# Adaptive-norm block: bidirectional delta rule, gated recurrence, output projection, feed-forward

A Trainium2 kernel in Tile, and a series of changes to it. Each change is traced through the code, then its result is given.

Weight pieces come from `wp` by DMA, are cut into F32R high and low parts, and each `mm3g` product is three matmuls per chunk accumulated in one PSUM bank. `dense_stream` walks `ORDER_DENSE`, applies the gates and stages results in DRAM, while the gram, solve, levels, gdn and hgrn work runs as generators resumed when `due[n] <= pe.us`. Within each `tc.manual_schedule` region the PE program keeps the order in which the code emits it; the other engines are scheduled by tracked dependences and by tag slots in the pools `wk`, `wh`, `hp` and `ps`. The `ada` pieces of s = 4 to 11 are scaled and, four to a sum, added by the vector engine into a `pT` tile, which `ada_flush()` transposes and reduces into four columns of `mod`; `gains()` turns `mod` into rows in `g_d`. After the streams, `norm` outputs have been merged by gates, and a second phase does the output projection, residuals and the inner network.

## The inputs

The reference program's inputs, by name, type and shape:

~~~text
x: float32 [1, 512, 1024]
c: float32 [1, 1024]
ctx: float32 [1, 256, 1024]
c_ctx: float32 [1024]
w_ada: float32 [1, 1024, 6144]
b_ada: float32 [1, 6144]
norm_g: float32 [1, 4, 1024]
w_in: float32 [1, 1024, 11296]
conv_w: float32 [1, 3, 3, 3072]
gdn_a_log: float32 [1, 2, 8]
gdn_dt_bias: float32 [1, 2, 8]
gdn_norm_w: float32 [1, 128]
hgrn_lb_logits: float32 [2, 2, 1024]
hgrn_norm_w: float32 [1, 128]
w_branch_a: float32 [1, 1024, 1024]
w_branch_b: float32 [1, 1024, 1024]
w_out: float32 [1, 1024, 1024]
w_mlp_in: float32 [1, 1024, 4096]
w_mlp_out: float32 [1, 4096, 1024]
~~~

## The kernel

This version passes the check below. Parts that the changes do not touch are left out, as marked.

~~~python
from contextlib import ExitStack
from itertools import chain, cycle
import numpy as np
import concourse.bacc as bacc
import concourse.bass as bass
import concourse.tile as tile
from concourse import mybir
from concourse.bass_utils import run_bass_kernel_spmd
F32 = mybir.dt.float32
F32R = mybir.dt.float32r
BF16 = mybir.dt.bfloat16
U8 = mybir.dt.uint8
AF = mybir.ActivationFunctionType
ALU = mybir.AluOpType
AP = bass.AP
PSUM = bass.MemoryType.PSUM
DRAM = bass.MemoryType.DRAM
P = 128
NK = 8
TL, TC = 512, 256
T = TL + TC
NB, NBL = 6, 4
NH = 8
EPS = 1e-6
LEVELS = (1, 2, 4, 8, 16, 32, 64)
OQ, OK_, OV, OGA, OA, OF, OQB, OI, OGB, OMG = 0, 1024, 2048, 3072, 4096, 4128, 6176, 7200, 8224, 9248
ORDER_DENSE = [('k', 0), ('f0', 0), ('qb', 0), ('gb', 0), ('k', 2), ('k', 1), ('k', 4), ('k', 3), ('k', 5), ('f1', 1), ('f0', 1), ('ib', 0), ('f1', 0), ('k', 6), ('k', 7), ('q', 0), ('qb', 1), ('v', 0), ('gb', 2), ('gb', 1), ('ga', 0), ('q', 1), ('f1', 2), ('f0', 2), ('v', 1), ('qb', 2), ('ga', 1), ('f0', 3), ('f1', 3), ('qb', 3), ('v', 2), ('q', 2), ('ib', 1), ('ga', 2), ('gb', 3), ('f0', 4), ('ada', 4, 0), ('qb', 4), ('ada', 4, 1), ('q', 3), ('f1', 5), ('ib', 2), ('f0', 5), ('ada', 4, 2), ('v', 3), ('gb', 4), ('f1', 4), ('ada', 4, 3), ('ga', 3), ('ada', 5, 0), ('qb', 5), ('ada', 5, 1), ('q', 4), ('ada', 5, 2), ('gb', 5), ('ada', 5, 3), ('f0', 6), ('ada', 6, 0), ('v', 4), ('f1', 6), ('ada', 6, 1), ('ga', 4), ('ada', 6, 2), ('qb', 6), ('ib', 3), ('ada', 6, 3), ('q', 5), ('ada', 7, 0), ('gb', 6), ('ada', 7, 1), ('f0', 7), ('f1', 7), ('ada', 7, 2), ('v', 5), ('ada', 7, 3), ('qb', 7), ('ada', 8, 0), ('ga', 5), ('q', 7), ('gb', 7), ('q', 6), ('ada', 8, 1), ('v', 6), ('ada', 8, 2), ('ga', 6), ('ada', 8, 3), ('v', 7), ('mg', 0), ('ada', 9, 0), ('ga', 7), ('ada', 9, 1), ('mg', 1), ('ada', 9, 2), ('mg', 2), ('ada', 9, 3), ('mg', 4), ('ada', 10, 0), ('mg', 3), ('ada', 10, 1), ('mg', 6), ('ada', 10, 2), ('mg', 12), ('mg', 7), ('mg', 5), ('ada', 10, 3), ('mg', 8), ('mg', 10), ('mg', 13), ('mg', 11), ('ada', 11, 0), ('mg', 9), ('ada', 11, 1), ('mg', 15), ('ada', 11, 2), ('mg', 14), ('ada', 11, 3)]
DELAY = {'c0': 0.74, 'g': 1.9, 'l': 2.31, 's': 0.75, 'gtr': 1.49, 'gpp': 1.49, 'gr': 1.98, 'gw': 2.9, 'gs': 1.2, 'gfin': 2.82, 'ltr': 1.32, 'lgm': 2.35, 'l32': 2.22, 'ln': 2.64, 'l64': 2.33, 'lx': 1.58, 'htr0': 6.56, 'htr': 1.14, 'hd': 0.75, 'hl': 3.66, 'hk': 0.82, 'hs': 2.24, 'ho': 0.7, 'hc': 2.91, 'hfin': 1.57, 'an': 1.79, 'bn': 4.37, 'n0': 16.4, 'fin': 2.0, 'l0': 16.0, 'lab': 0.26, 'lg': 28.07, 'lk': 8.0, 'l16': 2.2, 'ln16': 2.6, 'lv0': 12.0, 'lv': 2.29, 'g0': 5.16, 'g1': 0.93, 'gld': 6.81, 'h0': 6.0, 's0': 13.21, 'hd+': 0.7, 'hl+': 3.59, 'hk+': 0.66, 'hs+': 2.02, 'ho+': 0.75, 'hc+': 2.91, 'hfin+': 0.75, 'l32+': 2.22, 'ln+': 2.64, 'l64+': 2.3, 'lx+': 1.74}
ADA_AT = [2, 5]
WHOLE = [[4, 5, 6, 7], [0, 1, 2, 3, 4], [], []]
LAG, GAP, LAST = [0, 0, 1, 1], [0, 0, 0, 0], 0
XDVE, FDVE = (0, 1), (0, 1, 6, 7)
HPRI = 600
PARAMS = ("LAST",)
SETS = ("POOL_LO",)
POOL_LO = [('qb', 3), ('q', 1), ('q', 2), ('qb', 5), ('mg', 6), ('k', 0), ('ga', 0), ('mg', 8), ('k', 7), ('v', 7), ('v', 1), ('ga', 4), ('v', 5), ('v', 4), ('k', 5), ('k', 2), ('f0', 6), ('ga', 2), ('f1', 4), ('qb', 2), ('ga', 7), ('gb', 6), ('m1', 20), ('m1', 8), ('m1', 6), ('m1', 12), ('mg', 15), ('m2', 1, 0, 2), ('m2', 1, 0, 1), ('gb', 3), ('wb', 2), ('ib', 1, 0), ('m2', 0, 0, 4), ('m1', 13), ('mg', 14), ('m2', 1, 1, 3), ('wa', 5), ('m1', 21), ('q', 4), ('q', 3), ('m1', 9), ('m1', 30), ('m1', 1), ('m1', 19), ('m2', 0, 0, 6), ('m2', 1, 1, 2), ('v', 3), ('m2', 0, 1, 3), ('m2', 1, 1, 0), ('qb', 7), ('m2', 1, 1, 5), ('m1', 31), ('mg', 9)]
URGENT, TOP = 600, 1200
NSPLIT = 4
def uses():
    names = [("ada", s, j) for s in range(4) for j in range(4)]
    for n in ORDER_DENSE:
        names += [n + (0,), n + (1,)] if n[0] == "ib" else [n]
    names += [("wb", c) for c in range(NK)] + [("wa", c) for c in range(NK)]
    names += [("wo", k) for k in range(NK)]
    names += [("m1", c) for c in range(NSPLIT)] * 2 + [("m1", c) for c in range(NSPLIT, 16)]
    names += [("m2", 0, ch, p) for ch in range(2) for p in range(8)]
    names += [("m1", c) for c in range(16, 32)]
    names += [("m2", 1, ch, p) for ch in range(2) for p in range(8)]
    return names
def ada_tiles(s):
    return [2 * s, 2 * s + 1, 8 + 2 * s, 9 + 2 * s] if s < 4 else list(range(4 * s, 4 * s + 4))
PIECES = {n: i for i, n in enumerate(dict.fromkeys(uses()))}
def colpiece(w, c0):
    return w[:, c0 : c0 + P].reshape(NK, P, P).transpose(1, 0, 2).reshape(P, NK * P)
def pack_weights(d):
    w_in, ada = d["w_in"][0], d["w_ada"][0]
    out = np.empty((len(PIECES), P, NK * P), np.float32)
    offs = {"k": OK_, "q": OQ, "v": OV, "ga": OGA, "f0": OF, "f1": OF + 1024, "qb": OQB, "ib": OI, "gb": OGB, "mg": OMG}
# ... lines 59 to 76 left out
V_NORM, V_BADA, V_CONV, V_COND, V_GW, V_HW, V_LB = 0, 32, 80, 296, 312, 313, 314
NVEC = 346
# ... lines 79 to 88 left out
C_ID, C_TF, C_TB = range(3)
C_NF, C_NB, C_M16, C_M32, C_S, C_D, C_UP, C_LO, C_O16, C_O32, C_O64, C_LV = range(12)
NCONST = 3
NMASK = C_LV + len(LEVELS)
# ... lines 93 to 126 left out
def sub(t, off, dims):
    return AP(t.tensor, t.offset + off, [list(t.ap[0])] + [list(x) for x in dims])
class Timed:
    def __init__(self, pe):
        self.pe, self.engine, self.us = pe, pe.engine, 0.0
    def matmul(self, out, lhsT, rhs, **kw):
        n = 1
        for c in rhs.shape[1:]:
            n *= c
        self.us += (n if rhs.dtype == F32R and n >= 256 else 4 * n) / 2370
        return self.pe.matmul(out, lhsT, rhs, **kw)
    def transpose(self, out, x, m):
        self.us += 0.11
        return self.pe.transpose(out, x, m)
def block(ctx: ExitStack, tc, xT, ctxT, x, wp, wab, vec, consts, small, alog, dtb, out, dbg=None):
# ... lines 142 to 144 left out
    cp = ctx.enter_context(tc.tile_pool(name="cp", bufs=1))
    wpool = ctx.enter_context(tc.tile_pool(name="wpool", bufs=2))
    ps = ctx.enter_context(tc.tile_pool(name="ps", bufs=1, space=PSUM))
    dr = ctx.enter_context(tc.tile_pool(name="dr", bufs=1, space=DRAM))
    def bank(tag, bufs, name, n=512, p=P):
        return ps.tile([p, n], F32, tag=tag, bufs=bufs, name=name)
    def dn(name):
        return bank("d", 2, name)
    def hb(name):
        return bank("h", 2, name)
    lbs = cycle(("l", "v"))
    def lb(name):
        return bank(next(lbs), 1, name)
    def gb(name):
        return bank("g", 1, name)
    def dump(name, t):
        if name in dbg:
            sp.dma_start(dbg[name], t)
    vt = cp.tile([P, NVEC], F32, name="vt")
    with tc.high_priority(offset=3 * TOP):
        sp.dma_start(vt, vec)
    smt = cp.tile([64, 34], F32, name="smt")
    K = cp.tile([P, NCONST, P], F32, name="K")
    M = cp.tile([P, C_LV, P], BF16, name="M")
    MP = cp.tile([P, len(LEVELS), P], U8, name="MP")
    ident = K[:, C_ID, :]
    ones = cp.tile([P, P], F32, name="ones")
    dve.memset(ones, 1.0)
    colw = cp.tile([P, 1], F32, name="colw")
    dve.memset(colw, 1.0 / P)
    colr = cp.tile([P, 1], F32R, name="colr")
    act.copy(colr, colw)
    epst = cp.tile([P, 1], F32, name="epst")
    dve.memset(epst, EPS)
    hp = ctx.enter_context(tc.tile_pool(name="hp", bufs=1, side="right", reuse_waits="tile"))
    def parts(pool_, tags, dt, name, n=512, bufs=1):
        v = []
        for tag, m in tags:
            t = pool_.tile([P, m, n], dt, tag=tag, bufs=bufs if isinstance(bufs, int) else bufs.get(tag, 1), name=name)
            v += [t[:, i, :] for i in range(m)]
        return v
# ... lines 186 to 188 left out
    wh = hctx.enter_context(tc.tile_pool(name="wh", bufs=1, side="right", reuse_waits="tile"))
    wk = wctx.enter_context(tc.tile_pool(name="wk", bufs=1, reuse_waits="tile"))
    def stage(name, shape=(P, T)):
        return wk.tile(list(shape), F32, tag="st", bufs=4, name=name)
    xs = []
    with tc.high_priority(offset=3 * TOP):
        for tag, n in (("T1", 2), ("kFB", 2), ("X0", 1), ("X1", 1), ("kT", 1), ("kt", 1)):
            t = (wh if n == 2 else wk).tile([P, n, T], F32, tag=tag, bufs=2 if tag[0] == "X" else 1, name="xs")
# ... lines 197 to 200 left out
    def later():
        return tc.high_priority(offset=-URGENT)
    def bc(m, n):
        return m.unsqueeze(1).broadcast_to([P, n, P])
    def percol(s, w=P):
        return s.unsqueeze(2).broadcast_to([P, s.shape[1], w])
    queue, loaded, ready = [n for n in uses() if n[0] != "ada"], [], []
    RES = [("wo", k) for k in range(2, NK)]
    p2s = []
    def load():
        if queue:
            n = queue.pop(0)
            raw = wpool.tile([P, NK * P], F32, tag="wraw", bufs=2, name="wraw")
            sp.dma_start(raw, wp[PIECES[n]])
            loaded.append((n, raw))
    def cut(eng=dve):
        if loaded and (p2s or loaded[0][0] not in RES):
            n, raw = loaded.pop(0)
            if n in RES:
                hi, lo = (p2s[0].tile([P, NK * P], F32R, tag=f"u{2 * n[1] + i - 4}", bufs=1, name="wres") for i in range(2))
            elif n in ORDER_DENSE[2:4]:
                hi, lo = (q.tile([P, NK * P], F32R, tag=t, bufs=1, name=t) for q, t in (((wk, "pA"), (wk, "alo")) if n == ORDER_DENSE[2] else ((wh, "qBF"), (wh, "hk"))))
            else:
                hi = wpool.tile([P, NK * P], F32R, tag="whi", bufs=2, name="whi")
                lo = wpool.tile([P, NK * P], F32R, tag="wlo", bufs=2, name="wlo")
# ... lines 226 to 229 left out
            load()
    def weights(n, ahead=True):
        if not ready:
            if not loaded:
# ... lines 234 to 241 left out
    def split(x, hi, lo, eng=None):
        act.copy(hi, x)
        (eng or dve).tensor_tensor(lo, x, hi.bitcast(F32), ALU.subtract)
    def mm3g(out, wh, wl, xh, xl, c0, c1, start=True, stop=True, nk=NK):
        for k in range(nk):
            ks = slice(k * P, k * P + P)
            pe.matmul(out, wh[:, ks], xh[k][:, c0:c1], start=start and k == 0, stop=False)
            pe.matmul(out, wh[:, ks], xl[k][:, c0:c1], start=False, stop=False)
            pe.matmul(out, wl[:, ks], xh[k][:, c0:c1], start=False, stop=stop and k == nk - 1)
            yield
    def mm3(*a, **kw):
        for _ in mm3g(*a, **kw):
            pass
    cond = vt[:, V_COND : V_COND + 16]
    sc_ = cp.tile([P, 16], F32, name="sc_")
    cst = cp.tile([P, NK, 4], F32R, name="cst")
# ... lines 258 to 263 left out
    cstw = cp.tile([P, NK, 4], F32, name="cstw")
    dve.memset(cstw, 0.0)
    dve.tensor_copy(cstw[:, :, 0:2], sc3)
    mod = cp.tile([P, 48, 2], F32, name="mod")
    def ada_end(s, rs, pt):
        for c in range(4):
            pe.matmul(pt[:, 2 * c : 2 * c + 2], rs[:, c * P : c * P + P], smt[:4, 32:34], start=True, stop=True)
        pt3 = pt[:, :8].rearrange("p (a b) -> p a b", a=4)
        for j in (0, 2):
            c = ada_tiles(s)[j]
            dve.tensor_tensor(mod[:, c : c + 2, :], pt3[:, j : j + 2, :], percol(vt[:, V_BADA + c : V_BADA + c + 2], 2), ALU.add)
    ada_raw, ada_sum = [], [None, None]
    ada_tags = cycle(("alo", "pA"))
    ada_queue = [n for n in ORDER_DENSE if n[0] == "ada"]
    def ada_load():
        if ada_queue:
            t = wk.tile([P, NK * P], F32, tag=next(ada_tags), bufs=1, name="ada")
            sp.dma_start(t, wp[PIECES[ada_queue.pop(0)]])
            ada_raw.append(t)
    def ada(s, j):
        if not ada_raw:
            ada_load()
            ada_load()
        raw = ada_raw.pop(0)
        if j == 0:
            ada_sum[0] = wk.tile([P, 512], F32, tag="pT", bufs=1, name="asum")
        t = ada_sum[0]
        for kk in range(2):
            c = sc_[:, 4 * j + 2 * kk : 4 * j + 2 * kk + 1]
            if j + kk == 0:
                dve.tensor_scalar(t, raw[:, :512], c, None, ALU.mult)
            else:
                dve.scalar_tensor_tensor(t, raw[:, kk * 512 : kk * 512 + 512], c, t, ALU.mult, ALU.add)
        ada_load()
        if j == 3:
            ada_sum[1] = s
    def ada_flush():
        if ada_sum[1] is None:
            return
        c = 4 * ada_sum[1]
        ada_sum[1] = None
        pt = dn("adat")
        for i in range(4):
            pe.transpose(pt[:, i * P : i * P + P], ada_sum[0][:, i * P : i * P + P], ident)
        with tc.high_priority(offset=TOP):
            m = mod[:, c : c + 4, 0]
            dve.tensor_reduce(m, pt.rearrange("p (a b) -> p a b", a=4), mybir.AxisListType.X, ALU.add)
            dve.tensor_tensor(m, m, vt[:, V_BADA + c : V_BADA + c + 4], ALU.add)
    def run(g):
        while True:
            try:
                next(g)
            except StopIteration as e:
                return e.value
    st_l, st_c = hb("st_l"), hb("st_c")
    sq2 = wh.tile([P, 2, T], F32, tag="hk", bufs=1, name="sq")
    rstd = wk.tile([P, T], F32, tag="vs", bufs=1, name="rstd")
    gsc = cp.tile([P, NK, 2], F32, name="gsc")
    sp.dma_start(smt, small)
    def halves():
        for p, tag in cycle(((wk, "at0"), (wk, "at1"), (wk, "qg0"), (wk, "qg1"), (wk, "qT"), (wh, "qh"), (wh, "khat"), (wh, "khat"))):
            yield p.tile([P, 512], F32, tag=tag, bufs=2 if tag == "khat" else 1, name="araw")
    raws = halves()
    his, los = cycle(("At", "vT", "X0", "X1")), cycle(((wh, "hv"), (wk, "sg"), (wh, "hA"), (wk, "pT")))
    rstd = wk.tile([P, T], F32, tag="vs", bufs=1, name="rstd")
    def squares():
# ... lines 330 to 336 left out
        for t, c in ((st_l, slice(0, TL)), (st_c[:, :TC], slice(TL, T))):
            act.activation(rstd[:, c], t, AF.Sqrt, bias=epst, scale=1.0 / 1024)
            dve.reciprocal(rstd[:, c], rstd[:, c])
    def scale(k):
        (dve if k in XDVE else pool).tensor_tensor(xs[k], xs[k], rstd, ALU.mult)
    def modulate(s):
        row = lb("adarow")
        for k in range(NK):
# ... lines 345 to 348 left out
            else:
                hi = wk.tile([P, 512], F32R, tag=(t := next(his)), bufs=2 if t[0] == "X" else 1, name="ahi")
                act.copy(hi, raw)
                p, t = next(los)
                lo = p.tile([P, 512], F32R, tag=t, bufs=1, name="alo")
# ... lines 354 to 366 left out
        for k in range(2 * s, 2 * s + 2):
            full = wk.tile([P, T], F32, tag=f"d{k % 2}", bufs=1, name="full")
# ... lines 369 to 374 left out
    ab = cp.tile([P, 32], F32, name="ab")
    beta, la, g_, t1, t2, t3 = (cp.tile(N96, F32, name=x) for x in ("beta", "la", "g_", "t1", "t2", "t3"))
    ngg, neg, kds, dto = (cp.tile(N96, F32, name=x) for x in ("ngg", "neg", "kds", "dto"))
    grow = dr.tile([2, 96 * P], F32, name="grow")
    def strengths():
        wabt = wk.tile([P, NK * 32], F32, tag="d0", bufs=1, name="wabt")
        sp.dma_start(wabt, wab)
        wabs = wk.tile([P, NK, 64], F32R, tag="vs", bufs=1, name="wabs")
# ... lines 383 to 392 left out
        zab = wk.tile([64, T], F32, tag="d1", bufs=1, name="zab")
# ... lines 394 to 403 left out
        def rep(s):
            return s.unsqueeze(1).broadcast_to([P, NB, 16])
# ... lines 406 to 434 left out
        act.activation(dto, pt3, AF.Exp)
        dve.tensor_tensor(kds, pt3, g_, ALU.subtract)
        act.activation(kds, kds, AF.Exp)
        pgr = lb("pgr")
        gp = t2.rearrange("p n c -> p (n c)")
        dve.tensor_copy(gp.rearrange("p (c n) -> p c n", n=NB), g_.rearrange("p n c -> p c n"))
        pe.transpose(pgr[:96, :P], gp, ident)
        rows_ = wk.tile([96, 2, P], F32, tag="At", bufs=1, name="rows_")
# ... lines 443 to 447 left out
    sD = cp.tile([P, NH, 2, NB], F32, name="sD")
    sK = cp.tile([P, NH, 2, NB], F32, name="sK")
    ssq = cp.tile([P, NH, NB], F32, name="ssq")
    skn = cp.tile([P, NH, NB], F32, name="skn")
    def load_grow(t, h, d, nb, e):
        sp.dma_start(t[:, :nb, :].rearrange("p n c -> p (n c)"), AP(grow.tensor, grow.offset + (e * 16 + d * 8 + h) * NB * P, [[0, P], [1, nb * P]]))
    NZ = 2
    zp = [wk.tile([P, 10, 66], F32, tag=f"zp{i}", bufs=1, name=f"zp{i}") for i in range(NZ)]
    zc = [wk.tile([P, 258], F32, name=f"zc{i}") for i in range(NZ)]
    yz = wk.tile([P, 3, P], F32, name="yz")
    for t in zp + zc + [yz]:
        pool.memset(t, 0.0)
    cnt = [0]
    def conv(eng, a, b, ti, dst, dst_t=None):
# ... lines 462 to 468 left out
        def rest():
# ... lines 470 to 487 left out
            sg = wk.tile([P, T], F32, tag="sg", bufs=1, name="sg")
# ... lines 489 to 495 left out
            tr = wk.tile([P, T], F32, tag="vT", bufs=1, name="tr")
# ... lines 497 to 501 left out
    kT_d = dr.tile([NH, P, T], F32, name="kT_d")
    kt_d, vt_d = (dr.tile([NH, T, P], F32, name=x) for x in ("kt_d", "vt_d"))
    D_d = dr.tile([NH, 2, P, NBL, P], F32, name="D_d")
    At_d = dr.tile([NH, NB, P, P], F32, name="At_d")
    W_d = dr.tile([4, 96, 256], F32, name="W_d")
    z_d = dr.tile([16, P, TL], F32, name="z_d")
    gs_d = dr.tile([16, P, TL], F32, name="gs_d")
    q_d = dr.tile([NH, P, TL], F32, name="q_d")
    qb_d = dr.tile([NH, P, TL], F32, name="qb_d")
    f_d, k_d = (dr.tile([NH, 2, P, T], F32, name=x) for x in ("f_d", "k_d"))
    iv_d = dr.tile([NH, P, T], F32, name="iv_d")
    mg_d = dr.tile([16, P, TL], F32, name="mg_d")
    ms_d = dr.tile([16, TL], F32, name="ms_d")
    fa_d = dr.tile([16, TL], F32, name="fa_d")
    g_d = dr.tile([4, 1024], F32, name="g_d")
    def six(t):
        return t.rearrange("p (n c) -> p n c", n=NB)
    def decay(h, d, nb, t):
        pool.tensor_tensor(t[:, :nb, :], t[:, :nb, :], bc(M[:, C_NF + d, :], nb), ALU.add)
        for n in range(nb):
            act.activation(t[:, n, :], t[:, n, :], AF.Exp, bias=ngg[:, n, d * 8 + h : d * 8 + h + 1])
    def gram(h):
        kT = wk.tile([P, T], F32, tag="gT", bufs=1, name="kTg")
        sp.dma_start(kT, kT_d[h])
        kt = wk.tile([P, T], F32, tag="gt", bufs=1, name="ktg")
        sp.dma_start(six(kt), kt_d[h].rearrange("(n p) c -> p n c", p=P))
        yield "ltr"
        jk = wk.tile([P, P], F32, tag="jk", bufs=1, name="jk")
        for n in range(NB):
            act.activation(jk, kt[:, n * P : n * P + P], AF.Square, accum_out=ssq[:, h, n : n + 1])
        dve.tensor_scalar(ssq[:, h, :], ssq[:, h, :], EPS, None, ALU.add)
        rk2 = wk.tile([P, NB], F32, tag="rk2", bufs=1, name="rk2")
        dve.reciprocal(rk2, ssq[:, h, :])
        for d in range(2):
            dve.tensor_tensor(sD[:, h, d, :], beta[:, :, d * 8 + h], rk2, ALU.mult)
            dve.tensor_tensor(sK[:, h, d, :], sD[:, h, d, :], kds[:, :, d * 8 + h], ALU.mult)
        L = []
        with later():
            for d in range(2):
                t = wk.tile([P, NB, P], F32, tag=f"d{d}", bufs=1, name=f"L{d}")
                load_grow(t, h, d, NB, 0)
                decay(h, d, NB, t)
                sp.dma_start(D_d[h, d], t[:, :NBL, :])
                L.append(t)
            At = wk.tile([P, NB, P], F32, tag="At", bufs=1, name="At")
            for t, x, d in ((At, L[0], 0), (L[1], L[1], 1)):
                pool.tensor_tensor(t, x, percol(sD[:, h, d, :]), ALU.mult)
            pool.tensor_tensor(L[0], At, L[1], ALU.add)
        for n0, n1 in ((0, 4), (4, 6)):
            pgm = bank("l", 1, "pgm")
            for n in range(n0, n1):
                ks = kT[:, n * P : n * P + P]
                pe.matmul(pgm[:, (n - n0) * P : (n - n0 + 1) * P], ks, ks, start=True, stop=True)
            yield "lgm"
            w = (n1 - n0) * P
            dve.scalar_tensor_tensor(At[:, n0:n1, :].rearrange("p n c -> p (n c)"), pgm[:, :w], -1.0, L[0][:, n0:n1, :].rearrange("p n c -> p (n c)"), ALU.mult, ALU.mult)
        sp.dma_start(At_d[h].rearrange("n j i -> j n i"), At)
    def solve(bt):
        hs = slice(2 * bt, 2 * bt + 2)
        act.activation(skn[:, hs, :], ssq[:, hs, :], AF.Sqrt)
        Ab = wk.tile([96, 256], F32, tag="Ab", bufs=2, name="Ab")
# ... lines 563 to 565 left out
        for j in range(14, 0, -1):
            n = 15 - j
            t_ = wk.tile([96, 2, j, n], F32, tag="pT", bufs=1, name="pT")
# ... lines 569 to 575 left out
    def compact(h):
        wc = wk.tile([P, NB, 16], F32, tag="wc", bufs=2, name="wc")
        sp.dma_start(wc, AP(W_d.tensor, W_d.offset + h * NB * P * 16, [[16, P], [P * 16, NB], [1, 16]]))
        return wc
    def levels(h):
        wc16 = compact(h)
        X = [wk.tile([P, NB, P], F32, tag=f"X{d}", bufs=2, name=f"X{d}") for d in range(2)]
        At = wk.tile([P, NB, P], F32, tag="Av", bufs=1, name="At2")
        sp.dma_start(At, At_d[h].rearrange("n j i -> j n i"))
        for n0 in (0, 3):
            ns = slice(n0, n0 + 3)
            Xf, Xb = (x[:, ns, :] for x in X)
            def lt(tag, w):
                return wk.tile([P, 3, w], F32, tag="lv" + tag, bufs=1, name="lv" + tag)
            def masked(t, w, m, nb):
                c = w.shape[2]
                x = w.unsqueeze(2).broadcast_to([P, 3, nb, c])
                pool.tensor_tensor(t.rearrange("p n (b c) -> p n b c", b=nb), x, sub(M, m, [[0, 3], [c, nb], [1, c]]), ALU.mult)
                return t
            def flip(t, x):
                dve.transpose(t.rearrange("p n c -> p (n c)"), x.rearrange("p n c -> p (n c)"))
                return t
            def off(m):
                t = lt("b", P)
                pool.tensor_tensor(t, At[:, ns, :], bc(M[:, m, :], 3), ALU.mult)
                return t
            def mmu(lhs, rhs, w, name):
                o = bank("v", 1, name)
                for u in range(3):
                    pe.matmul(o[:, u * w : u * w + w], lhs[:, u, :], rhs[:, u, :], start=True, stop=True)
                return o[:, : 3 * w].rearrange("p (n c) -> p n c", n=3)
# ... lines 607 to 671 left out
    def dense(n, mk=dn, zipped=False):
        if n[0] == "ib":
            return (yield from dense_v(n[1]))
        kind, h = n
        hi, lo = weights(n, n not in ORDER_DENSE[:4])
        a, b = mk("pl"), None
        g = [mm3g(a, hi, lo, hh, hl, 0, TL)]
        if kind in ("f0", "f1", "k", "v"):
            b = mk("pc")
            g.append(mm3g(b[:, :TC], hi, lo, hh, hl, TL, T))
        if zipped:
            for x in zip(*g):
                yield
        else:
            yield from chain(*g)
        if kind in ("q", "k", "v"):
            dst = {"q": (q_d[h],), "k": (kT_d[h], kt_d[h]), "v": (None, vt_d[h])}[kind]
            return conv(dve, a, b, "qkv".index(kind) * 8 + h, *dst)
        st = stage(kind)
        with tc.high_priority(offset=TOP):
            if b is not None:
                s2 = stage(kind)
                for p, c in ((a, slice(0, TL)), (b[:, :TC], slice(TL, T))):
                    act.activation(st[:, c], p, AF.Sigmoid)
                    act.activation(s2[:, c], p, AF.Sigmoid, scale=-1.0)
                sp.dma_start(f_d[h, int(kind[1])], st)
                sp.dma_start(k_d[h, int(kind[1])], s2)
                return None
            st = st[:, :TL]
            act.activation(st, a, AF.Sigmoid)
            if kind == "qb":
                dve.tensor_tensor(st, a, st, ALU.mult)
            elif kind == "ga":
                dve.scalar_tensor_tensor(st, a, vt[:, V_GW : V_GW + 1], st, ALU.mult, ALU.mult)
            elif kind == "gb":
                dve.scalar_tensor_tensor(st, a, vt[:, V_HW : V_HW + 1], st, ALU.mult, ALU.mult)
        sp.dma_start({"qb": qb_d, "ga": gs_d, "gb": gs_d, "mg": mg_d}[kind][h + 8 * (kind == "gb")], st)
        return None
    def finish(o, row, mk, tag, sq, hi, lo, more=None):
        gs = (wh.tile([P, TL], F32, tag="qh", bufs=1, name="gsl") if tag == "h" else wk.tile([P, TL], F32, tag="at1", bufs=1, name="gsl"))
# ... lines 712 to 714 left out
        if more is not None:
            pool.tensor_tensor(sq, sq, more, ALU.add)
        act.copy(hi, sq)
        pool.tensor_tensor(lo, sq, hi.bitcast(F32), ALU.subtract)
        yield tag + "fin"
        for i, x in enumerate((hi, lo)):
            pe.matmul(stat[:1, :], colr, x, start=i == 0, stop=i == 1)
        dve.tensor_tensor(gs, o, gs, ALU.mult)
# ... lines 723 to 725 left out
    def gdn(h):
        qT = wk.tile([P, TL], F32, tag="qT", bufs=1, name="qT")
        sp.dma_start(qT, q_d[h])
        kT = wk.tile([P, T], F32, tag="kT", bufs=1, name="kTm")
        sp.dma_start(kT, kT_d[h])
        kt = wk.tile([P, T], F32, tag="kt", bufs=1, name="ktm")
        sp.dma_start(six(kt), kt_d[h].rearrange("(n p) c -> p n c", p=P))
        attn, qg = [], []
        for d in range(2):
            t = wk.tile([P, NBL, P], F32, tag=f"at{d}", bufs=1, name=f"at{d}")
            sp.dma_start(t, D_d[h, d])
            attn.append(t)
            e = wk.tile([P, NBL, P], F32, tag=f"qg{d}", bufs=1, name=f"qg{d}")
            load_grow(e, h, d, NBL, 1)
            qg.append(e)
        vs = wk.tile([P, NB, P], F32, tag="vs", bufs=1, name="vs")
        sp.dma_start(vs, vt_d[h].rearrange("(n p) c -> p n c", p=P))
        yield "gld"
        X = Xs[h]
        dve.tensor_tensor(vs, vs, percol(skn[:, h, :]), ALU.mult)
        pp = gb("pp")
        for n in range(NBL):
            pe.matmul(pp[:, n * P : n * P + P], kT[:, n * P : n * P + P], qT[:, n * P : n * P + P], start=True, stop=True)
        yield "gpp"
        with later():
            for d in range(2):
                t = attn[d]
                pool.tensor_tensor(qg[d], qg[d], qT.rearrange("p (n c) -> p n c", n=NBL), ALU.mult)
                dve.tensor_tensor(t, t, pp.rearrange("p (n c) -> p n c", n=NBL), ALU.mult)
            act.activation(qT, qT, AF.Square, scale=P * EPS**0.5)
        o = bank("o", 1, "og")
        S = [None, None]
        todo = 16
        for st in range(NB):
            at = [((4, 5, 0, 1, 2, 3), (5, 4, 3, 2, 1, 0))[d][st] for d in range(2)]
            col = [slice(d * 8 + h, d * 8 + h + 1) for d in range(2)]
            R = [vs[:, n, :] for n in at]
            if st:
                pr = gb("pr")
                for d, n in enumerate(at):
                    pe.matmul(pr[:, d * P : d * P + P], kT[:, n * P : n * P + P], S[d], start=True, stop=True)
                for d, n in enumerate(at):
                    R[d] = wk.tile([P, P], F32, tag=f"R{d}", bufs=1, name="R")
                    dve.scalar_tensor_tensor(R[d], pr[:, d * P : d * P + P], neg[:, n, col[d]], vs[:, n, :], ALU.mult, ALU.add)
                yield "gr"
            vn, vk = [], []
            pw = gb("pw")
            for d, n in enumerate(at):
                pe.matmul(pw[:, d * P : d * P + P], X[d][:, n, :], R[d], start=True, stop=True)
            for v, tag, sc in ((vk, "vk", sK), (vn, "vn", sD)):
                for d, n in enumerate(at):
                    if st >= 2 if v is vn else st < NB - 1:
                        t = wk.tile([P, P], F32, tag=f"{tag}{d}", bufs=1, name=tag)
                        act.activation(t, pw[:, d * P : d * P + P], AF.Copy, scale=sc[:, h, d, n : n + 1])
                        v.append(t)
            if st >= 2:
                for d, n in enumerate(at):
                    pe.matmul(o[:, n * P : n * P + P], S[d], qg[d][:, n, :], start=todo == 16, stop=False)
                    todo -= 1
            yield "gw"
            if st < NB - 1:
                pS = gb("pS")
                for d, n in enumerate(at):
                    pe.matmul(pS[:, d * P : d * P + P], kt[:, n * P : n * P + P], vk[d], start=True, stop=True)
                for d, n in enumerate(at):
                    S2 = wk.tile([P, P], F32, tag=f"S{d}", bufs=2, name="S")
                    if st:
                        dve.scalar_tensor_tensor(S2, S[d], dto[:, n, col[d]], pS[:, d * P : d * P + P], ALU.mult, ALU.add)
                    else:
                        dve.tensor_copy(S2, pS[:, d * P : d * P + P])
                    S[d] = S2
            if st >= 2:
                for d, n in enumerate(at):
                    todo -= 1
                    pe.matmul(o[:, n * P : n * P + P], vn[d], attn[d][:, n, :], start=False, stop=todo == 0)
            yield "gs"
        yield from finish(o, h, gb, "g", *(wk.tile([P, TL], t, tag=n, bufs=1, name="sq") for t, n in ((F32, "qg0"), (F32R, "qg1"), (F32R, "at0"))), qT)
        if f"oa{h}" in dbg:
            t = wk.tile([P, TL], F32, tag="qT", bufs=1, name="dbo")
            act.copy(t, o)
            dump(f"oa{h}", t)
    def hgrn(h):
        kFB = wh.tile([P, 2, T], F32, tag="kFB", bufs=1, name="kFB")
        T1 = wh.tile([P, 2, T], F32, tag="T1", bufs=1, name="T1")
        for d in range(2):
            c = d * 8 + h
            sp.dma_start(T1[:, d, :], f_d[h, d])
            sp.dma_start(kFB[:, d, :], k_d[h, d])
            pool.tensor_scalar(T1[:, d, :], T1[:, d, :], olb[:, c : c + 1], lbt[:, c : c + 1], ALU.mult, ALU.add)
            pool.tensor_scalar(kFB[:, d, :], kFB[:, d, :], olb[:, c : c + 1], 0.0, ALU.mult, ALU.add)
        q = wh.tile([P, TL], F32, tag="qh", bufs=1, name="qh")
        sp.dma_start(q, qb_d[h])
        qBF = wh.tile([P, 2, TL], F32, tag="qBF", bufs=1, name="qBF")
        pool.tensor_tensor(qBF[:, 0, :], q, T1[:, 1, :TL], ALU.mult)
        pool.tensor_tensor(qBF[:, 1, :], q, T1[:, 0, :TL], ALU.mult)
        kd = wh.tile([P, TL], F32, tag="khat", bufs=2, name="kdiag")
        pool.tensor_tensor(kd, kFB[:, 0, :TL], kFB[:, 1, :TL], ALU.add)
        v = wh.tile([P, NB, P], F32, tag="hv", bufs=1, name="hv")
        sp.dma_start(v.rearrange("p n c -> p (n c)"), iv_d[h])
        yield "htr" if h else "htr0"
        A = wh.tile([P, NBL, P], F32, tag="hA", bufs=1, name="hA")
        pd = hb("pd")
        for n in range(NBL):
            pe.matmul(pd[:, n * P : n * P + P], kd[:, n * P : n * P + P], q[:, n * P : n * P + P], start=True, stop=True)
        yield "hd"
        dve.tensor_tensor(A, pd.rearrange("p (n c) -> p n c", n=NBL), bc(ident, NBL), ALU.mult)
        Tm, nT = T1, T
        for l, m in enumerate(LEVELS):
            kh = wh.tile([P, TL], F32, tag="khat", bufs=2, name="khat")
# ... lines 835 to 861 left out
        S = []
# ... lines 863 to 866 left out
        for d in range(2):
            s = wh.tile([P, P], F32, tag=f"hS{d}", bufs=2, name="hS")
# ... lines 869 to 875 left out
        for st in range(NBL):
# ... lines 877 to 883 left out
            if st < NBL - 1:
                for d, n in enumerate((st, 3 - st)):
                    s = wh.tile([P, P], F32, tag=f"hS{d}", bufs=2, name="hS")
# ... lines 887 to 889 left out
        yield from finish(o, 8 + h, hb, "h", *(wh.tile([P, TL], t, tag=n, bufs=b, name="sq") for t, n, b in ((F32, "khat", 2), (F32R, "khat", 2), (F32R, "hA", 1))))
        if f"ob{h}" in dbg:
            t = wh.tile([P, TL], F32, tag="khat", bufs=2, name="dbo2")
# ... lines 893 to 895 left out
    def pull():
        if rests:
            t, g = rests[0]
            try:
                next(g)
            except StopIteration:
                rests.pop(0)
                finished.add(t)
# ... lines 904 to 942 left out
    def dense_stream(four):
        for t, g in zip(ORDER_DENSE, four):
            while True:
                try:
                    next(g)
                except StopIteration as e:
                    rests.append((t, e.value or iter(())))
                    break
                pull()
                yield
            if t == ORDER_DENSE[0]:
                cut()
        order = ORDER_DENSE[4:]
        while order:
            t = order.pop(0)
            extra = order.pop(0) if order and order[0][0] == "ada" else None
            g = dense(t)
            n = 0
            while True:
                try:
                    next(g)
                except StopIteration as e:
                    rests.append((t, e.value or iter(())))
                    break
                n += 1
                if n == ADA_AT[0] and extra:
                    ada(*extra[1:])
                if n == ADA_AT[1]:
                    ada_flush()
                pull()
                yield
        while rests:
            pull()
        ada_flush()
        while ("norm", 1) not in finished:
            yield "blocked"
        m0.extend(parts(hp, [("h0", 3), ("h1", 3)], F32, "m0") + [wk.tile([P, TL], F32, tag=f"X{i}", bufs=2, name="m0") for i in range(2)])
        yh, yl = ys[1]
        for c in range(NK):
# ... lines 982 to 987 left out
            if c == 2:
                gains()
# ... lines 990 to 995 left out
        for c in range(NK):
# ... lines 997 to 1000 left out
            with tc.high_priority(offset=TOP):
                dve.tensor_tensor(g, g, a, ALU.mult)
                pool.tensor_tensor(g, g, m0[c], ALU.add)
                split(g, mh[c], ml[c])
    m0, mh, ml, ys = [], [], [], {}
    gtags = cycle(("sg", "zp0", "zp1"))
    def gate(i):
        g = wk.tile([P, TL], F32, tag=next(gtags), bufs=1, name="gt")
        sp.dma_start(g, mg_d[i])
        return g
    def gains():
        g = cp.tile([P, 4, NK], F32, name="gains")
        for j, (n, m) in enumerate(((1, 2), (3, 5), (2, 4))):
            w, x = vt[:, V_NORM + 8 * n : V_NORM + 8 * n + 8], mod[:, 8 * m : 8 * m + 8, 0]
            if n == 2:
                dve.tensor_scalar(g[:, 3, :], x, 1.0, None, ALU.add)
                x = g[:, 3, :]
            dve.tensor_tensor(g[:, j, :], x, w, ALU.mult)
        dve.tensor_copy(g[:, 3, :], mod[:, 24:32, 0])
        pt = dn("gainst")
        pe.transpose(pt[:32, :P], g.rearrange("p a b -> p (a b)"), ident)
        t = cp.tile([32, P], F32, name="gainsr")
        act.copy(t, pt[:32, :P])
        sp.dma_start(g_d.rearrange("a (b c) -> (a b) c", c=P), t)
    def rows_of(i, t):
        sp.dma_start(t, g_d[i : i + 1, :].partition_broadcast(P).rearrange("p a b -> p (a b)"))
        return t
    YA = [(x, 1) for x in ("X0", "X1", "at0", "at1", "qg0", "qg1", "qT", "kT", "kt", "d0", "d1", "vs", "vT", "At")] + [("pA", 2)]
    YB = [("T1", 3), ("kFB", 3), ("qBF", 2), ("qh", 1), ("khat", 1), ("khat", 1), ("hk", 3), ("hv", 1), ("hA", 1)]
    def norm(i):
        hs = slice(8 * i, 8 * i + 8)
        y = parts((wk, wh)[i], (YA, YB)[i], F32R, "y", bufs={"X0": 2, "X1": 2, "khat": 2})
        ys[i] = y[:NK], y[NK:]
        fs = cp.tile([64, 64], F32, name=f"fs{i}")
        sp.dma_start(fs, ms_d[hs, :].rearrange("r (a b) -> (r a) b", b=64))
        dve.tensor_scalar(fs, fs, (P * EPS * EPS, P * EPS)[i], None, ALU.add)
        act.activation(fs, fs, AF.Sqrt)
        dve.reciprocal(fs, fs)
        sp.dma_start(fa_d[hs, :].rearrange("r (a b) -> (r a) b", b=64), fs)
        yield "n0"
        for r in range(8):
            z, fb = (stage("zf")[:, :TL] for _ in range(2))
            sp.dma_start(z, z_d[8 * i + r])
            sp.dma_start(fb, fa_d[8 * i + r : 8 * i + r + 1, :].partition_broadcast(P).rearrange("p a b -> p (a b)"))
            pool.tensor_tensor(z, z, fb, ALU.mult)
            split(z, ys[i][0][r], ys[i][1][r])
            yield "an" if i == 0 else "bn"
        finished.add(("norm", i))
    def needs(delay, *ts):
        while not all(t in finished for t in ts):
            yield 0.5
        yield delay
    Xs = {}
    lbt = cp.tile([P, 16], F32, name="lbt")
    olb = cp.tile([P, 16], F32, name="olb")
    def constants():
        lg = vt[:, V_LB : V_LB + 32]
        le = cp.tile([P, 32], F32, name="le")
        lm = cp.tile([P, 16], F32, name="lm")
# ... lines 1060 to 1084 left out
    def levels_stream():
        for h in range(NH):
            yield from needs("lv0" if h % 2 == 0 else "lv", ("solve", h // 2), *([("gdn", h - 2)] if h > 1 else []))
            Xs[h] = yield from levels(h)
            finished.add(("levels", h))
# ... lines 1090 to 1103 left out
    def solve_stream():
        for bt in range(4):
            yield from needs("s0", ("gram", bt))
            yield from solve(bt)
            finished.add(("solve", bt))
# ... lines 1109 to 1112 left out
    with tc.manual_schedule(engines={pe.engine}):
        dense_work = dense_stream(four)
        pe.us = 0.0
        while streams:
            for n in sorted(streams):
                if due[n] <= pe.us:
# ... lines 1119 to 1121 left out
                    except StopIteration:
                        del streams[n]
                        continue
                    if "s" in streams and isinstance(wait, str):
                        wait = DELAY.get(wait + "+", wait)
                    due[n] = pe.us + (DELAY[wait] if isinstance(wait, str) else wait)
# ... lines 1128 to 1131 left out
    p2 = ctx.enter_context(tc.tile_pool(name="p2", bufs=1, reuse_waits="tile"))
    p2s.append(p2)
    hctx.close()
    ph = ctx.enter_context(tc.tile_pool(name="ph", bufs=1, side="right", reuse_waits="tile"))
    def tokens(b):
        return slice(b * P, b * P + P)
    def half(ch):
        return slice(ch * 512, ch * 512 + 512)
    def mmt(o, xh, xl, wh_, wl_, b, start, stop):
        for i, (st, w) in enumerate(((xh, wh_), (xh, wl_), (xl, wh_))):
            for ch, a in enumerate(o):
                pe.matmul(a, st[:, tokens(b)], w[:, half(ch)], start=start and i == 0, stop=stop and i == 2)
    def square_sum(ss, i, t):
        act.activation(junk, t, AF.Square, accum_out=ss[:, i : i + 1])
        if i == 0:
            dve.tensor_scalar(ss[:, 0:1], ss[:, 0:1], 1.0 / 1024, EPS, ALU.mult, ALU.add)
    def inv_rms(ss):
        act.activation(ss[:, 2:3], ss[:, 1:2], AF.Sqrt, bias=ss[:, 0:1], scale=1.0 / 1024)
        dve.reciprocal(ss[:, 2:3], ss[:, 2:3])
        return ss[:, 2:3]
    def sums():
        return p2.tile([P, 3], F32, tag="ss", bufs=6, name="ss")
    x2 = [p2.tile([P, 1024], F32, tag=f"x{b}", bufs=1, name="x2") for b in range(NBL)]
    zz = p2.tile([P, TL], F32, tag="zz", bufs=2, name="zz")
    for i in range(16)[::-1]:
        p2.tile([P, 1024], F32, tag=f"u{i}", bufs=1, name="u")
# ... lines 1158 to 1166 left out
    g1b = rows_of(0, hp.tile([P, 1024], F32, tag="h0", bufs=1, name="g1b"))
    g2b, s2b = (rows_of(i, p2.tile([P, 1024], F32, tag=f"u{10 + i}", bufs=1, name="g2b")) for i in (2, 3))
    junk = ph.tile([P, 512], F32, name="junk")
    h2h, h2l = ([ph.tile([P, 4, TL], F32R, name=f"h2{x}{i}") for i in range(2)] for x in "hl")
    def out_norm(b, o):
        ss = sums()
        t = (p2 if b % 2 else hp).tile([P, 2, 512], F32, tag="u14" if b % 2 else "h1", bufs=1, name="t")
# ... lines 1174 to 1177 left out
    def residual(b, t, r):
# ... lines 1179 to 1184 left out
        for ch in range(2):
            xn = p2.tile([P, 512], F32, tag="zz", bufs=2, name="xn")
# ... lines 1187 to 1205 left out
    acc = [hp.tile([P, 1024], F32, tag=f"h{i}", bufs=1, name="acc") for i in range(2, 6)]
    g3b = rows_of(1, hp.tile([P, 1024], F32, tag="h6", bufs=1, name="g3b"))
    sf = [sums() for _ in range(NBL)]
    for hf in range(2):
        us = [p2.tile([P, 1024], F32R, tag=f"u{i}", bufs=1, name="u") for i in range(16)]
        uh, ul = ([us[c // 2 * 2 + i][:, half(c % 2)] for c in range(16)] for i in range(2))
        def inner(c, c0, c1):
# ... lines 1213 to 1215 left out
            t = p2.tile([P, TL], F32, tag="zz", bufs=2, name="u")[:, : c1 - c0]
# ... lines 1217 to 1256 left out
ORDER = ("xT", "ctxT", "x", "wp", "wab", "vec", "consts", "small", "alog", "dtb")
# ... lines 1258 to 1273 left out
def kernel(**inputs):
    arrays = layout(inputs)
    nc = bacc.Bacc("TRN2", target_bir_lowering=False, num_devices=1, dynamic_dma_scratch_size=1024)
    args = [nc.dram_tensor("in_" + n, a.shape, mybir.dt.from_np(a.dtype), kind="ExternalInput").ap() for n, a in arrays.items()]
    out = nc.dram_tensor("out_0", (TL, 1024), F32, kind="ExternalOutput").ap()
# ... lines 1279 to 1284 left out
~~~

## The check

Each version is built for the chip and then run in the instruction-level simulator with its race detector on. The run must end, and the outputs must be finite and agree with the reference within bounds. A version can fail by a data race (a PSUM bank conflict among them), a semaphore race, a deadlock, NaN or inf, wrong values, a read of memory that it has not written, or a refusal by the build. The simulator fills memory that was never written with NaN and refuses most reads of bytes that still belong to an earlier tile. Tile gives a tile its slot at its first write; tiles of one tag take their slots in the order in which the code first writes them, while other ready work may be reordered; a deadlock over slots is found when the kernel is built.

## Change 1, to the kernel above

~~~diff
--- before.py
+++ after.py
@@ -24,7 +24,7 @@
 EPS = 1e-6
 LEVELS = (1, 2, 4, 8, 16, 32, 64)
 OQ, OK_, OV, OGA, OA, OF, OQB, OI, OGB, OMG = 0, 1024, 2048, 3072, 4096, 4128, 6176, 7200, 8224, 9248
-ORDER_DENSE = [('k', 0), ('f0', 0), ('qb', 0), ('gb', 0), ('k', 2), ('k', 1), ('k', 4), ('k', 3), ('k', 5), ('f1', 1), ('f0', 1), ('ib', 0), ('f1', 0), ('k', 6), ('k', 7), ('q', 0), ('qb', 1), ('v', 0), ('gb', 2), ('gb', 1), ('ga', 0), ('q', 1), ('f1', 2), ('f0', 2), ('v', 1), ('qb', 2), ('ga', 1), ('f0', 3), ('f1', 3), ('qb', 3), ('v', 2), ('q', 2), ('ib', 1), ('ga', 2), ('gb', 3), ('f0', 4), ('ada', 4, 0), ('qb', 4), ('ada', 4, 1), ('q', 3), ('f1', 5), ('ib', 2), ('f0', 5), ('ada', 4, 2), ('v', 3), ('gb', 4), ('f1', 4), ('ada', 4, 3), ('ga', 3), ('ada', 5, 0), ('qb', 5), ('ada', 5, 1), ('q', 4), ('ada', 5, 2), ('gb', 5), ('ada', 5, 3), ('f0', 6), ('ada', 6, 0), ('v', 4), ('f1', 6), ('ada', 6, 1), ('ga', 4), ('ada', 6, 2), ('qb', 6), ('ib', 3), ('ada', 6, 3), ('q', 5), ('ada', 7, 0), ('gb', 6), ('ada', 7, 1), ('f0', 7), ('f1', 7), ('ada', 7, 2), ('v', 5), ('ada', 7, 3), ('qb', 7), ('ada', 8, 0), ('ga', 5), ('q', 7), ('gb', 7), ('q', 6), ('ada', 8, 1), ('v', 6), ('ada', 8, 2), ('ga', 6), ('ada', 8, 3), ('v', 7), ('mg', 0), ('ada', 9, 0), ('ga', 7), ('ada', 9, 1), ('mg', 1), ('ada', 9, 2), ('mg', 2), ('ada', 9, 3), ('mg', 4), ('ada', 10, 0), ('mg', 3), ('ada', 10, 1), ('mg', 6), ('ada', 10, 2), ('mg', 12), ('mg', 7), ('mg', 5), ('ada', 10, 3), ('mg', 8), ('mg', 10), ('mg', 13), ('mg', 11), ('ada', 11, 0), ('mg', 9), ('ada', 11, 1), ('mg', 15), ('ada', 11, 2), ('mg', 14), ('ada', 11, 3)]
+ORDER_DENSE = [('k', 0), ('f0', 0), ('qb', 0), ('gb', 0), ('k', 2), ('k', 1), ('k', 4), ('k', 3), ('k', 5), ('f1', 1), ('f0', 1), ('ib', 0), ('f1', 0), ('k', 6), ('k', 7), ('q', 0), ('qb', 1), ('v', 0), ('gb', 2), ('gb', 1), ('ga', 0), ('q', 1), ('f1', 2), ('f0', 2), ('v', 1), ('qb', 2), ('ga', 1), ('f0', 3), ('f1', 3), ('qb', 3), ('v', 2), ('q', 2), ('ib', 1), ('ga', 2), ('gb', 3), ('f0', 4), ('qb', 4), ('q', 3), ('f1', 5), ('ib', 2), ('f0', 5), ('v', 3), ('gb', 4), ('f1', 4), ('ga', 3), ('qb', 5), ('q', 4), ('gb', 5), ('f0', 6), ('v', 4), ('f1', 6), ('ga', 4), ('qb', 6), ('ib', 3), ('q', 5), ('gb', 6), ('f0', 7), ('f1', 7), ('v', 5), ('qb', 7), ('ga', 5), ('q', 7), ('gb', 7), ('q', 6), ('v', 6), ('ga', 6), ('v', 7), ('mg', 0), ('ga', 7), ('mg', 1), ('mg', 2), ('mg', 4), ('mg', 3), ('mg', 6), ('mg', 12), ('mg', 7), ('mg', 5), ('mg', 8), ('mg', 10), ('mg', 13), ('mg', 11), ('mg', 9), ('mg', 15), ('mg', 14)]
 DELAY = {'c0': 0.74, 'g': 1.9, 'l': 2.31, 's': 0.75, 'gtr': 1.49, 'gpp': 1.49, 'gr': 1.98, 'gw': 2.9, 'gs': 1.2, 'gfin': 2.82, 'ltr': 1.32, 'lgm': 2.35, 'l32': 2.22, 'ln': 2.64, 'l64': 2.33, 'lx': 1.58, 'htr0': 6.56, 'htr': 1.14, 'hd': 0.75, 'hl': 3.66, 'hk': 0.82, 'hs': 2.24, 'ho': 0.7, 'hc': 2.91, 'hfin': 1.57, 'an': 1.79, 'bn': 4.37, 'n0': 16.4, 'fin': 2.0, 'l0': 16.0, 'lab': 0.26, 'lg': 28.07, 'lk': 8.0, 'l16': 2.2, 'ln16': 2.6, 'lv0': 12.0, 'lv': 2.29, 'g0': 5.16, 'g1': 0.93, 'gld': 6.81, 'h0': 6.0, 's0': 13.21, 'hd+': 0.7, 'hl+': 3.59, 'hk+': 0.66, 'hs+': 2.02, 'ho+': 0.75, 'hc+': 2.91, 'hfin+': 0.75, 'l32+': 2.22, 'ln+': 2.64, 'l64+': 2.3, 'lx+': 1.74}
 ADA_AT = [2, 5]
 WHOLE = [[4, 5, 6, 7], [0, 1, 2, 3, 4], [], []]
@@ -37,7 +37,7 @@
 URGENT, TOP = 600, 1200
 NSPLIT = 4
 def uses():
-    names = [("ada", s, j) for s in range(4) for j in range(4)]
+    names = [("ada", s, j) for s in range(12) for j in range(4)]
     for n in ORDER_DENSE:
         names += [n + (0,), n + (1,)] if n[0] == "ib" else [n]
     names += [("wb", c) for c in range(NK)] + [("wa", c) for c in range(NK)]
@@ -274,7 +274,8 @@
             dve.tensor_tensor(mod[:, c : c + 2, :], pt3[:, j : j + 2, :], percol(vt[:, V_BADA + c : V_BADA + c + 2], 2), ALU.add)
     ada_raw, ada_sum = [], [None, None]
     ada_tags = cycle(("alo", "pA"))
-    ada_queue = [n for n in ORDER_DENSE if n[0] == "ada"]
+    ada_queue = [("ada", s, j) for s in range(4, 12) for j in range(4)]
+    ada_todo = ada_queue[:]
     def ada_load():
         if ada_queue:
             t = wk.tile([P, NK * P], F32, tag=next(ada_tags), bufs=1, name="ada")
@@ -309,6 +310,9 @@
             m = mod[:, c : c + 4, 0]
             dve.tensor_reduce(m, pt.rearrange("p (a b) -> p a b", a=4), mybir.AxisListType.X, ALU.add)
             dve.tensor_tensor(m, m, vt[:, V_BADA + c : V_BADA + c + 4], ALU.add)
+    def ada_next():
+        ada_flush()
+        ada(*ada_todo.pop(0)[1:])
     def run(g):
         while True:
             try:
@@ -811,8 +815,8 @@
             c = d * 8 + h
             sp.dma_start(T1[:, d, :], f_d[h, d])
             sp.dma_start(kFB[:, d, :], k_d[h, d])
-            pool.tensor_scalar(T1[:, d, :], T1[:, d, :], olb[:, c : c + 1], lbt[:, c : c + 1], ALU.mult, ALU.add)
-            pool.tensor_scalar(kFB[:, d, :], kFB[:, d, :], olb[:, c : c + 1], 0.0, ALU.mult, ALU.add)
+            act.activation(T1[:, d, :], T1[:, d, :], AF.Identity, bias=lbt[:, c : c + 1], scale=olb[:, c : c + 1])
+            act.activation(kFB[:, d, :], kFB[:, d, :], AF.Copy, scale=olb[:, c : c + 1])
         q = wh.tile([P, TL], F32, tag="qh", bufs=1, name="qh")
         sp.dma_start(q, qb_d[h])
         qBF = wh.tile([P, 2, TL], F32, tag="qBF", bufs=1, name="qBF")
@@ -955,7 +959,7 @@
         order = ORDER_DENSE[4:]
         while order:
             t = order.pop(0)
-            extra = order.pop(0) if order and order[0][0] == "ada" else None
+            extra = ada_todo.pop(0) if t[0] == "mg" else None
             g = dense(t)
             n = 0
             while True:
@@ -985,8 +989,7 @@
             yield from mm3g(a, hi, lo, yh, yl, 0, TL)
             with tc.high_priority(offset=TOP):
                 dve.tensor_tensor(m0[c], g, a, ALU.mult)
-            if c == 2:
-                gains()
+            ada_next()
         while ("norm", 0) not in finished:
             yield "blocked"
         m = parts(hp, [(f"h{i}", 3) for i in range(2, 8)], F32R, "m")
@@ -1002,6 +1005,9 @@
                 dve.tensor_tensor(g, g, a, ALU.mult)
                 pool.tensor_tensor(g, g, m0[c], ALU.add)
                 split(g, mh[c], ml[c])
+            ada_next()
+        ada_flush()
+        gains()
     m0, mh, ml, ys = [], [], [], {}
     gtags = cycle(("sg", "zp0", "zp1"))
     def gate(i):
@@ -1025,7 +1031,7 @@
     def rows_of(i, t):
         sp.dma_start(t, g_d[i : i + 1, :].partition_broadcast(P).rearrange("p a b -> p (a b)"))
         return t
-    YA = [(x, 1) for x in ("X0", "X1", "at0", "at1", "qg0", "qg1", "qT", "kT", "kt", "d0", "d1", "vs", "vT", "At")] + [("pA", 2)]
+    YA = [(x, 1) for x in ("X0", "X1", "at0", "at1", "qg0", "qg1", "qT", "kT", "kt", "d0", "d1", "vs", "vT", "At", "gT", "gt")]
     YB = [("T1", 3), ("kFB", 3), ("qBF", 2), ("qh", 1), ("khat", 1), ("khat", 1), ("hk", 3), ("hv", 1), ("hA", 1)]
     def norm(i):
         hs = slice(8 * i, 8 * i + 8)
~~~

The change moves the ada pieces out of ORDER_DENSE into the mg and merge loops, calls gains() last, puts norm's y tiles in gT and gt instead of pA, and moves hgrn's gate scaling to act. Two things are to be checked: whether every mod column that gains() reads is summed and flushed by then, and whether gT and gt are free of gram's tiles when norm(0) writes them.

`gains()` reads `mod[:, 8 * m : 8 * m + 8, 0]` for m = 2, 5 and 4 and `mod[:, 24:32, 0]`: columns 16 to 47. `ada_flush()` writes four columns from 4s, and `ada_todo` holds s = 4 to 11, 32 pieces. The sixteen `mg` entries take s = 4 to 7, and each merge loop takes eight more. An `mg` product yields eight times, so a sum closed at n = 2 is flushed at n = 5; `ada_next()` flushes before it adds, and the last `ada_flush()` covers (11, 3). All eight sums reach `mod` before `gains()`.

In the printed code only `gram` and now `YA` use `gT` and `gt`. Two [P, 1, 512] tiles replace the two halves of `pA`, so `y` still has 16 parts, and each new one fits a 768-element slot. `pA` stays with `ada_load()`, which now runs on into the merge loops. `norm(0)` reads `z_d` rows 0 to 7, one per gdn head; gdn(h) uses `Xs[h]`, `levels(h)` waits for `("solve", h // 2)`, and solve for `("gram", bt)`. Every `gram` read therefore precedes the `y` writes and needs nothing from them.

The `act` forms compute scale * in + bias, the same scaling.

Verdict: it passes the check.

Result: the version passed the check.

## Change 2, on top of change 1

~~~diff
--- before.py
+++ after.py
@@ -977,7 +977,6 @@
                 yield
         while rests:
             pull()
-        ada_flush()
         while ("norm", 1) not in finished:
             yield "blocked"
         m0.extend(parts(hp, [("h0", 3), ("h1", 3)], F32, "m0") + [wk.tile([P, TL], F32, tag=f"X{i}", bufs=2, name="m0") for i in range(2)])
@@ -989,7 +988,8 @@
             yield from mm3g(a, hi, lo, yh, yl, 0, TL)
             with tc.high_priority(offset=TOP):
                 dve.tensor_tensor(m0[c], g, a, ALU.mult)
-            ada_next()
+            if c == 2:
+                gains()
         while ("norm", 0) not in finished:
             yield "blocked"
         m = parts(hp, [(f"h{i}", 3) for i in range(2, 8)], F32R, "m")
~~~

The change removes the ada_flush() after the rests loop and replaces ada_next() in the first merge loop with a gains() call at c == 2, keeping the later ada_next() calls and final gains(). Two things are to be checked: whether two gains() calls leave in g_d the values that rows_of must read, and whether all mod columns each call reads are written before it.

Each `gains()` call fills tiles named `gains` and `gainsr` in `cp`, one slot each, and sends the whole of `g_d`. The call at c == 2 is emitted first, so its transpose and DMA free the slots before the second call, and the overlapping `g_d` writes are ordered. `rows_of` comes after the streams and would read the second call's rows. Two calls alone do no harm.

`mod` columns 4s to 4s + 3 are written by the flush for s. The sixteen `mg` entries consume (4, 0) to (7, 3). The last piece is added at n = 2 and flushed at n = 5 of its eight yields, so the removed `ada_flush()` had nothing left to do; columns 16 to 31 are written.

The first merge loop now consumes no piece. At c == 2 `gains()` reads 16:24 safely, then with m = 5 reads `mod[:, 40:48, 0]`, and with m = 4 `mod[:, 32:40, 0]`; neither has been written. The second loop's eight `ada_next()` calls reach only s = 8 and 9, so columns 40 to 47 stay unwritten for the final call too; the first call meets them earlier.

Verdict: it reads memory that it has not written, or goes out of bounds.

Result: the version read memory that it had not written, or went out of bounds.

~~~text
RuntimeError: Attempt to read data for sbuf tensor mod_124 (id: 32) accessed memory that's uninitialized
~~~

## Change 3, on top of change 1

~~~diff
--- before.py
+++ after.py
@@ -815,8 +815,8 @@
             c = d * 8 + h
             sp.dma_start(T1[:, d, :], f_d[h, d])
             sp.dma_start(kFB[:, d, :], k_d[h, d])
-            act.activation(T1[:, d, :], T1[:, d, :], AF.Identity, bias=lbt[:, c : c + 1], scale=olb[:, c : c + 1])
-            act.activation(kFB[:, d, :], kFB[:, d, :], AF.Copy, scale=olb[:, c : c + 1])
+            pool.tensor_scalar(T1[:, d, :], T1[:, d, :], olb[:, c : c + 1], lbt[:, c : c + 1], ALU.mult, ALU.add)
+            pool.tensor_scalar(kFB[:, d, :], kFB[:, d, :], olb[:, c : c + 1], 0.0, ALU.mult, ALU.add)
         q = wh.tile([P, TL], F32, tag="qh", bufs=1, name="qh")
         sp.dma_start(q, qb_d[h])
         qBF = wh.tile([P, 2, TL], F32, tag="qBF", bufs=1, name="qBF")
@@ -977,7 +977,6 @@
                 yield
         while rests:
             pull()
-        ada_flush()
         while ("norm", 1) not in finished:
             yield "blocked"
         m0.extend(parts(hp, [("h0", 3), ("h1", 3)], F32, "m0") + [wk.tile([P, TL], F32, tag=f"X{i}", bufs=2, name="m0") for i in range(2)])
~~~

The change returns hgrn's scaling of T1 and kFB from act.activation to pool.tensor_scalar and removes the ada_flush() after the rests loop. Two things are to be checked: whether each completed sum in the pT tile reaches mod before a later ada() starts a new one, and whether T1 and kFB hold the same scaled values, ordered before their readers, when pool writes them.

`ada()` sets `ada_sum[1] = s` when j == 3, and the next j == 0 takes a new `pT` tile. The sixteen `mg` entries take (4, 0) to (7, 3), one each, at n == 2. `dense` of an `mg` piece yields eight times, so `ada_flush()` at n == 5 runs in the same entry and clears `ada_sum[1]`. After the sixteenth entry nothing is pending, and the removed call would have returned at once. In the merge loops `ada_next()` flushes before it adds: (8, 3), (9, 3) and (10, 3) are flushed by the following call, and (11, 3) by the `ada_flush()` in front of `gains()`. Each sum reaches `mod` before its successor starts.

`pool.tensor_scalar` on `T1` computes x * olb + lbt, and on `kFB` x * olb + 0.0, the values that scale and bias gave. Both tiles are in SBUF, which the Pool engine can access. The writes are in place on slices that the two DMAs filled, and the readers, `qBF`, `kd` and the level work, are emitted later on those tiles, so tracked dependences order DMA, scaling and reads.

Verdict: it passes the check.

Result: the version passed the check.
